# A change to a kernel

A Trainium2 kernel in Tile. Each change is traced through the code before it is run; then its result is given, and at the end why.

## The inputs

From the reference program:

~~~python
D_MODEL = 1024
BATCH = 1
SEQ = 512
DEPTH = 1
MEM_LEN = 256
HG_HEADS = 4
HG_KEY_DIM = 128
HG_VAL_DIM = 128
HG_CHUNK = 64
HG_QK = HG_HEADS * HG_KEY_DIM
HG_V = HG_HEADS * HG_VAL_DIM
SB_HEADS = 8
SB_HEAD_DIM = 64
SB_W = SB_HEADS * SB_HEAD_DIM
SB_BLOCK = 128
XA_HEADS = 4
XA_HEAD_DIM = D_MODEL // XA_HEADS
XA_W = XA_HEADS * XA_HEAD_DIM
N_GROUPS = 4
EXPERTS_PER_GROUP = 4
N_EXPERTS = N_GROUPS * EXPERTS_PER_GROUP
TOP_K_INNER = 2
EXPERT_FF = 512
IN_SPLITS = (HG_QK, HG_QK, HG_V, HG_V, SB_W, SB_W, SB_W, D_MODEL, D_MODEL)
N_IN = HG_QK * 2 + HG_V * 2 + SB_W * 3 + D_MODEL * 2
LN_EPS = 1e-5
RMS_EPS = 1e-6
DN_ALPHA = (2 * DEPTH) ** 0.25
DN_BETA = (8 * DEPTH) ** -0.25
kernel_name = "hybrid_hgrn2_stickbreaking_hmoe_deepnorm"
_drawn_inputs = setup_inputs
def setup_inputs(seed: int = 0) -> dict:
    key = jax.random.key(seed)
    ks = jax.random.split(key, 32)
    f32 = jnp.float32
    def nrm(k, shape, scale):
        return jax.random.normal(k, shape, f32) * scale
    def gain(k, shape):
        return jnp.ones(shape, f32) + 0.02 * jax.random.normal(k, shape, f32)
    return {
        "x": nrm(ks[0], (BATCH, SEQ, D_MODEL), 1.0),
        "mem": nrm(ks[1], (BATCH, MEM_LEN, D_MODEL), 1.0),
        "ln_in_g": gain(ks[2], (D_MODEL,)),
        "ln_in_b": nrm(ks[3], (D_MODEL,), 0.02),
        "w_in": nrm(ks[4], (DEPTH, D_MODEL, N_IN), D_MODEL ** -0.5),
        "hg_lb_logits": nrm(ks[5], (DEPTH + 1, HG_QK), 0.1),
        "hg_norm_g": gain(ks[6], (DEPTH, HG_VAL_DIM)),
        "w_branch_a": nrm(ks[7], (DEPTH, HG_V, D_MODEL), HG_V ** -0.5 * DN_BETA),
        "w_branch_b": nrm(ks[8], (DEPTH, SB_W, D_MODEL), SB_W ** -0.5 * DN_BETA),
        "w_mix_out": nrm(ks[9], (DEPTH, D_MODEL, D_MODEL), D_MODEL ** -0.5 * DN_BETA),
        "ln1_g": gain(ks[10], (DEPTH, D_MODEL)),
        "ln1_b": nrm(ks[11], (DEPTH, D_MODEL), 0.02),
        "xa_wq": nrm(ks[12], (DEPTH, D_MODEL, XA_W), D_MODEL ** -0.5),
        "xa_wk": nrm(ks[13], (DEPTH, D_MODEL, XA_W), D_MODEL ** -0.5),
        "xa_wv": nrm(ks[14], (DEPTH, D_MODEL, XA_W), D_MODEL ** -0.5 * DN_BETA),
        "xa_wo": nrm(ks[15], (DEPTH, XA_W, D_MODEL), XA_W ** -0.5 * DN_BETA),
        "ln2_g": gain(ks[16], (DEPTH, D_MODEL)),
        "ln2_b": nrm(ks[17], (DEPTH, D_MODEL), 0.02),
        "router_wg": nrm(ks[18], (DEPTH, D_MODEL, N_GROUPS), D_MODEL ** -0.5),
        "router_bg": nrm(ks[19], (DEPTH, N_GROUPS), 0.01),
        "router_we": nrm(ks[20], (DEPTH, D_MODEL, N_EXPERTS), D_MODEL ** -0.5),
        "router_be": nrm(ks[21], (DEPTH, N_EXPERTS), 0.01),
        "moe_w1": nrm(ks[22], (DEPTH, N_EXPERTS, D_MODEL, EXPERT_FF), D_MODEL ** -0.5),
        "moe_w3": nrm(ks[23], (DEPTH, N_EXPERTS, D_MODEL, EXPERT_FF), D_MODEL ** -0.5),
        "moe_w2": nrm(ks[24], (DEPTH, N_EXPERTS, EXPERT_FF, D_MODEL), EXPERT_FF ** -0.5 * DN_BETA),
        "ln3_g": gain(ks[25], (DEPTH, D_MODEL)),
        "ln3_b": nrm(ks[26], (DEPTH, D_MODEL), 0.02),
    }
def setup_inputs(seed=0):
    import zlib
    import numpy as np
    out = dict(_drawn_inputs(seed))
    spreads = {}
    factors = {'hg_lb_logits': 4.735,
     'hg_norm_g': 27.669,
     'router_bg': 22.019,
     'router_be': 34.094,
     'ln3_g': 21.811,
     'ln3_b': 21.869}
    for name, (base, spread) in spreads.items():
        noise = np.random.default_rng([zlib.crc32(name.encode()), seed]).standard_normal(out[name].shape)
        drawn = base * np.exp(spread * noise) if base else spread * noise
        out[name] = __import__('jax').numpy.asarray(drawn.astype(out[name].dtype))
    for name, factor in factors.items():
        out[name] = (out[name] * factor).astype(out[name].dtype)
    return out
~~~

## The kernel

This version passes the check below. Parts that the changes do not touch are left out, as marked.

~~~python
from contextlib import ExitStack
import concourse.bass as bass
import concourse.tile as tile
from concourse import mybir
from concourse._compat import with_exitstack
F32 = mybir.dt.float32
F32R = mybir.dt.float32r
BF = mybir.dt.bfloat16
I8 = mybir.dt.int8
I32 = mybir.dt.int32
AF = mybir.ActivationFunctionType
ALU = mybir.AluOpType
AX = mybir.AxisListType
P = 128
T = 512
NT = 4
D = 1024
ALPHA = 2.0 ** 0.25
WARM = 14
class Weights:
    def __init__(self, nc, ahead):
        self.nc, self.ahead = nc, ahead
        self.other = ()
        self.src, self.raw_free, self.raw, self.parts = [], [], {}, {}
        self.out_free, self.own = [], {}
        self.loaded = self.split = 0
        self.limit = 1 << 30
    def add(self, ap):
        self.src.append(ap)
        return len(self.src) - 1
    def buffers(self, raw=(), out=()):
        self.raw_free += raw
        self.out_free += out
        self.load()
    def load(self):
        while self.raw_free and self.loaded < len(self.src):
            ap, buf = self.src[self.loaded], self.raw_free.pop(0)
# ... lines 38 to 40 left out
    def prepare(self, upto):
        while self.split <= min(upto, self.limit, len(self.src) - 1):
# ... lines 43 to 45 left out
            hi, lo = self.own[j] = self.out_free.pop(0)
            raw = self.raw.pop(j)
            self.nc.scalar.copy(hi, raw)
            eng = self.nc.gpsimd if j in self.other else self.nc.vector
            eng.tensor_tensor(lo, raw, hi.bitcast(F32), op=ALU.subtract)
            n = self.src[j].shape[-1]
            self.parts[j] = tuple(a.rearrange("p (k n) -> p k n", n=n) for a in (hi, lo))
            self.split += 1
            self.raw_free.append(raw)
# ... lines 55 to 58 left out
    def done(self, j):
        del self.parts[j]
        self.out_free.append(self.own.pop(j))
@with_exitstack
def tile_kernel(ctx, tc, x, mem, ln_in_g, ln_in_b, w_in, hg_lb_logits, hg_norm_g, w_branch_a, w_branch_b,
                w_mix_out, ln1_g, ln1_b, xa_wq, xa_wk, xa_wv, xa_wo, ln2_g, ln2_b,
                router_wg, router_bg, router_we, router_be, moe_w1, moe_w3, moe_w2, ln3_g, ln3_b, out):
    nc = tc.nc
    ctx.enter_context(tc.manual_schedule())
    pp = ctx.enter_context(tc.tile_pool(name="pp", bufs=1))
    ps = ctx.enter_context(tc.tile_pool(name="ps", bufs=4, space=bass.MemoryType.PSUM))
# ... lines 70 to 72 left out
    W = Weights(nc, 2)
    def block(w, c0, nk):
        return [W.add(w[2 * q * P:(2 * q + 2) * P, c0:c0 + 512].rearrange("(k p) n -> p k n", p=P))
# ... lines 76 to 84 left out
    q_v.append(block(xa_wv, 512, 8))
    q_wo = [block(xa_wo, c, 8) for c in (0, 512)]
    q_w1, q_w3, q_w2 = {}, {}, {}
    for e in range(17):
        if e < 16:
            q_w1[e], q_w3[e] = block(moe_w1[0, e], 0, 8), block(moe_w3[0, e], 0, 8)
        if e > 0:
            q_w2[e - 1] = [W.add(moe_w2[0, e - 1, k * P:(k + 1) * P].rearrange("(k p) n -> p k n", p=P))
                           for k in range(4)]
    def acc():
        return ps.tile([P, 512], F32, tag="acc", name=nc.get_next_instruction_name() + "_acc")
    def msp():
        return ps.tile([P, 512], F32, tag="ms", name=nc.get_next_instruction_name() + "_ms")
    def slot(i, shape, dt=F32, name=None):
        return pp.tile(shape, dt, tag=f"slot{i}", name=name)
    def work(name, shape, dt=F32, bufs=2):
        return pp.tile(shape, dt, tag=name, bufs=bufs, name=nc.get_next_instruction_name() + name)
    xres = pp.tile([P, NT, D], F32, name="xres")
    nc.sync.dma_start(xres[:, 0], x[0:P])
    def row_bcast(ap, n):
        return bass.AP(tensor=ap.tensor, offset=ap.offset, ap=[[0, P], [1, n]])
    gb_in = pp.tile([P, 2, D], F32, tag="gb", name="gb_in")
    for i, v in enumerate((ln_in_g, ln_in_b)):
        nc.sync.dma_start(gb_in[:, i], row_bcast(v, D))
    def load_gb(g, b):
        t = pp.tile([P, 2, D], F32, tag="gb", name=nc.get_next_instruction_name() + "gb")
        nc.gpsimd.dma_start(t[:, 0], row_bcast(g, D))
        nc.gpsimd.dma_start(t[:, 1], row_bcast(b, D))
        return t[:, 0], t[:, 1]
    raws = pp.tile([P, 4, 1024], F32, name="raws")
    outs = pp.tile([P, 4, 2, 1024], F32R, name="outs")
    W.buffers([raws[:, i] for i in range(2)], [(outs[:, i, 0], outs[:, i, 1]) for i in range(4)])
    nc.sync.dma_start(xres[:, 1], x[P:2 * P])
    W.buffers([raws[:, i] for i in (2, 3)])
    for t in (2, 3):
        nc.sync.dma_start(xres[:, t], x[t * P:(t + 1) * P])
    ident = pp.tile([P, P], F32, name="ident")
# ... lines 122 to 124 left out
    mhalf = pp.tile([P, 16], F32, name="mhalf")
# ... lines 126 to 130 left out
    def split(hi, lo, src):
        nc.scalar.copy(hi, src)
        nc.vector.tensor_tensor(lo, src, hi.bitcast(F32), op=ALU.subtract)
# ... lines 134 to 143 left out
    def begin(gen, wait=0):
        side.append([gen, wait])
# ... lines 146 to 150 left out
    def half_stats(xt, st, i):
        nc.vector.bn_stats(st[:, i], xt[:, i * 512:(i + 1) * 512])
    def ln_stats(xt, st=None):
        if st is None:
            st = work("bnst", [P, 2, 6])
            half_stats(xt, st, 0)
        half_stats(xt, st, 1)
        mv = work("bnmv", [P, 4], bufs=4)
        nc.vector.bn_aggr(mv[:, 0:2], st.rearrange("p a b -> p (a b)"))
# ... lines 160 to 167 left out
    def transposed(xt, hi, lo, t, nk=8, reverse=False):
        for q in range(nk // 4):
            p = msp()
# ... lines 171 to 175 left out
            split(hi[q][:, :, t * P:(t + 1) * P], lo[q][:, :, t * P:(t + 1) * P], pv)
# ... lines 177 to 180 left out
    def natural(qs, xh, xl, evac, tiles=range(NT), before=None):
        accs = [acc() for t in tiles]
        for qi, j in enumerate(qs):
            if before:
                before(qi)
            w = W.get(j)
# ... lines 187 to 191 left out
            W.done(j)
    def natural_major(qss, xh, xl, evac, before=None):
        for t in range(NT):
            if before:
                before(t)
            for c, qs in enumerate(qss):
                a = acc()
                for qi, j in enumerate(qs):
                    piece(a, qi, len(qs), W.get(j), lambda k: xh(k, t), lambda k: xl(k, t))
                    if t == NT - 1:
                        W.done(j)
# ... lines 203 to 205 left out
    def trans(qs, xh, xl, evac, n=T):
        accs = [acc() for m in range(4)]
        for qi, j in enumerate(qs):
            wh, wl = W.get(j)
            for m, a in enumerate(accs):
# ... lines 211 to 217 left out
            W.done(j)
    def trans_major(qs, xh, xl, evac):
        ws = [W.get(j) for j in qs]
        for m in range(4):
            a = acc()
            for qi, (wh, wl) in enumerate(ws):
# ... lines 224 to 229 left out
        for j in qs:
            W.done(j)
    hTh = [slot(i, [P, 4, T], F32R, name=f"hTh{i}") for i in (0, 1)]
    hTl = [slot(i + 2, [P, 4, T], F32R, name=f"hTl{i}") for i in (0, 1)]
    def cols(ts):
        return lambda k, t: ts[k // 4][:, k % 4, t * P:(t + 1) * P]
    def rows(ts):
# ... lines 237 to 249 stand in the diff
        nc.gpsimd.tensor_scalar(sm[:, 5:6], sm[:, 3:4], sm[:, 4:5], 1.0 / D, op0=ALU.add, op1=ALU.mult)
        nc.gpsimd.tensor_scalar(sm[:, 6:7], sm[:, 5:6], 1e-5, None, op0=ALU.add)
        rsqrt(sm[:, 7:8], sm[:, 6:7])
    def act_normalise(xt, sm, gb):
        nc.vector.scalar_tensor_tensor(xt, xt, sm[:, 2:3], gb[0], op0=ALU.add, op1=ALU.mult)
        nc.vector.scalar_tensor_tensor(xt, xt, sm[:, 7:8], gb[1], op0=ALU.mult, op1=ALU.add)
    def entry():
        gb = gb_in[:, 0], gb_in[:, 1]
        W.prepare(q_i[0])
        transposed(xres[:, 0], hTh, hTl, 0)
        W.prepare(q_i[1])
        mv = ln_stats(xres[:, 1])
        W.prepare(q_i[3])
        normalise(xres[:, 1], mv, gb)
        sm = act_mean(xres[:, 2])
        yield 4
        transposed(xres[:, 1], hTh, hTl, 1, reverse=True)
        act_std(xres[:, 2], sm)
        act_normalise(xres[:, 2], sm, gb)
        sm = act_mean(xres[:, 3])
        act_std(xres[:, 3], sm)
        yield 3
        transposed(xres[:, 2], hTh, hTl, 2)
        act_normalise(xres[:, 3], sm, gb)
        yield 4
        transposed(xres[:, 3], hTh, hTl, 3, reverse=True)
    warm = msp()
    for i in range(WARM):
        nc.tensor.matmul(warm[:, 0:P], ident, ident, start=True, stop=True)
    layer_norm(xres[:, 0], (gb_in[:, 0], gb_in[:, 1]))
    lbl = pp.tile([P, 2, 4], F32, name="lbl")
    for r in range(2):
        nc.gpsimd.dma_start(lbl[:, r], hg_lb_logits[r].rearrange("(h p) -> p h", p=P))
    normg = pp.tile([P, P], F32, name="normg")
    nc.gpsimd.dma_start(normg, row_bcast(hg_norm_g, P))
# ... lines 285 to 287 left out
    masks = pp.tile([P, 2, 7, 64], I8, name="masks")
# ... lines 289 to 298 left out
    lb = pp.tile([P, 8], F32, name="lb")
    lbm = pp.tile([P, 4], F32, name="lbm")
# ... lines 301 to 306 left out
    nc.vector.tensor_scalar(lb[:, 4:8], lb[:, 0:4], -1.0, 1.0, op0=ALU.mult, op1=ALU.add)
    FF = slot(5, [P, 4, T], name="hgF")
    K = slot(7, [P, 4, T], name="hgK")
# ... lines 310 to 323 stand in the diff
    tots = slot(6, [P, 2048], name="hgtot")
    tot = {1: FF.rearrange("p h t -> p (h t)")}
    o_ = 0
    for lv in range(1, 8):
        n = 2048 >> lv
# ... lines 329 to 334 stand in the diff
        for h in range(4):
            p = msp()
            for c in range(4):
                s = slice(c * P, (c + 1) * P)
# ... lines 339 to 344 left out
        def strided(x, offset, dims):
            x = x[:, 0:1]
            return bass.AP(tensor=x.tensor, offset=x.offset + offset, ap=[list(x.ap[0])] + dims)
# ... lines 348 to 354 stand in the diff
                    nc.scalar.copy(keys[r].rearrange("p v (b u i) -> p v b u i", u=2, i=m)[:, :, :, w],
                                   kv[:, :, w, :, w])
            yield 2
            for r in range(2):
                p = msp()
                for hh in range(2):
                    for c in range(2):
                        qs = Q[:, 2 * r + hh, 2 * c * P:(2 * c + 2) * P]
                        nc.tensor.matmul(p[:, (2 * hh + c) * P:(2 * hh + c + 1) * P],
                                         keys[r][:, 2 * hh + c],
# ... lines 365 to 383 left out
        tc_ = pp.tile([P, 16], F32, name="tchunk")
# ... lines 385 to 389 left out
        for c in range(4):
            s = slice(c * P, (c + 1) * P)
            if c < 3:
# ... lines 393 to 399 stand in the diff
                hs = slice(h * P, (h + 1) * P)
                nc.tensor.matmul(o[:, hs], ST[:, h, c], V[:, c, hs], start=True, stop=c == 0)
                if c:
                    nc.tensor.matmul(o[:, hs], Q[:, h, s], S[:, hs], start=False, stop=True)
            yield 1
            if c < 3:
                dsp = msp()
# ... lines 407 to 413 stand in the diff
                        nc.vector.tensor_copy(S2[:, hs], dsp[:, hs])
                    else:
# ... lines 416 to 428 stand in the diff
            yield 4
            transposed(on, [oTa_h], [oTa_l], c, nk=4)
            yield 1
    begin(hgrn())
    QS = slot(11, [P, 4, T], name="sbQ")
# ... lines 434 to 440 stand in the diff
                                normg[:, None, :].to_broadcast([P, 4, P]), op=ALU.mult)
    natural(q_g, cols(hTh), cols(hTl), ev_g)
    trans(q_qs, rows(hTh), rows(hTl), lambda m, a: nc.scalar.copy(QS[:, m], a))
    trans(q_ks, rows(hTh), rows(hTl), lambda m, a: nc.scalar.copy(KS[:, m], a))
    natural(q_vs, cols(hTh), cols(hTl), lambda t, a: nc.scalar.copy(VS[:, t], a))
    Y = [pp.tile([P, 4, T], F32, tag="gb", name="ya0"), None]
    trans(q_ga[0], rows(hTh), rows(hTl), lambda m, a: nc.scalar.activation(Y[0][:, m], a, AF.Sigmoid))
# ... lines 448 to 451 left out
    sbk = pp.tile([P, 2, T + 1], F32, name="sbk")
    def stick():
        items = [(pr, e, b) for pr in range(4) for e in range(2) for b in range(4)]
        AT, wts, o = {}, {}, {}
        def weights(pr, e, b):
            es = slice(64 * e, 64 * e + 64)
            n = (b + 1) * P
# ... lines 459 to 467 stand in the diff
            nc.scalar.activation(kt[:, ev], zt[:, ev], AF.Sigmoid, scale=-0.125)
            if b > 0:
                nc.scalar.activation(kt[:, od], zt[:, od, ::-1], AF.Sigmoid, scale=-0.125)
# ... lines 471 to 474 left out
            nc.gpsimd.affine_select(be[:, d], be[:, d], pattern=[[2 * w - 1, P]], compare_op=ALU.is_gt, fill=0.0,
                                    base=0, channel_multiplier=1 - 2 * w)
            nc.vector.tensor_tensor_scan(rest[:, :n][:, ::-1], kp[:, n:0:-1], kp[:, n:0:-1], 1.0, ALU.mult,
# ... lines 478 to 481 left out
            wts[pr, e, b] = be
        def turn(pr, e, b):
            if b == 0:
                AT[pr, e] = slot((4, 7)[e], [P, 4, T], name=f"sbAT{pr}{e}")
            be = wts.pop((pr, e, b))
            n = (b + 1) * P
            tp = msp()
            for j in range(b + 1):
                nc.tensor.transpose(tp[:, j * P:(j + 1) * P], be[:, j * P:(j + 1) * P], ident)
            nc.scalar.copy(AT[pr, e][:, :b + 1, b * P:n], tp[:, :n].rearrange("p (j n) -> p j n", n=P))
        def values(pr, e):
            h = 2 * pr + e
            es = slice(64 * e, 64 * e + 64)
            if e == 0:
                o[pr] = msp()
# ... lines 497 to 512 left out
    trans(q_ga[1], rows(hTh), rows(hTl), lambda m, a: nc.scalar.activation(Y[1][:, m], a, AF.Sigmoid))
    for cb in range(2):
        trans(q_ba[cb], lambda k: oTa_h[:, k], lambda k: oTa_l[:, k],
              lambda m, a: nc.vector.tensor_tensor(Y[cb][:, m], Y[cb][:, m], a, op=ALU.mult))
    gt = [slot(5 + cb, [P, 4, T], name=f"gateb{cb}") for cb in range(2)]
# ... lines 518 to 523 stand in the diff
    nc.gpsimd.dma_start(memt, mem.rearrange("(t p) d -> p t d", p=P))
    def turned(o, i):
        o, i = (x.rearrange("p (c w n) -> p c w n", w=2, n=P) for x in (o, i))
        return (o[:, :, 0], i[:, :, 0]), (o[:, :, 1], i[:, :, 1, ::-1])
    for cb in range(2):
        def ev_b(m, a):
# ... lines 530 to 532 left out
            for (hi, x), (lo, _) in zip(turned(mTh[cb][:, m], g), turned(mTl[cb][:, m], g)):
                split(hi, lo, x)
        trans_major(q_bb[cb], lambda k: oTb_h[:, k], lambda k: oTb_l[:, k], ev_b)
    gb1 = load_gb(ln1_g, ln1_b)
    def residual(cb):
        def ev(t, a):
            s = xres[:, t, cb * 512:(cb + 1) * 512]
            nc.vector.scalar_tensor_tensor(s, s, ALPHA, a, op0=ALU.mult, op1=ALU.add)
# ... lines 541 to 551 left out
    def ev_mix1(c, t, a):
        residual(1)(t, a)
        layer_norm(xres[:, t], gb1)
# ... lines 555 to 559 left out
    def x1_side():
        yield 8
        for t in range(NT):
            transposed(xres[:, t], x1h, x1l, t)
# ... lines 564 to 576 left out
    def project_q(hp):
# ... lines 578 to 582 left out
        trans(q_xq[hp], rows(x1h), rows(x1l), ev_q)
    PT = {}
    xt, ex = {}, {}
    def scores(h, tp):
        s = msp()
        for u in range(2):
            t = 2 * tp + u
            for kk in range(2):
                mm3(s[:, u * 256:(u + 1) * 256], qT[h][:, 0, kk, t * P:(t + 1) * P],
                    qT[h][:, 1, kk, t * P:(t + 1) * P], KX[h // 2][:, 0, h % 2 * 2 + kk],
                    KX[h // 2][:, 1, h % 2 * 2 + kk], kk == 0, kk == 1)
# ... lines 594 to 600 stand in the diff
                                 accum_out=mx[:, 4 + u:5 + u])
        nc.vector.reciprocal(mx[:, 6:8], mx[:, 4:6])
        for u in range(2):
            us = slice(u * 256, (u + 1) * 256)
            nc.vector.tensor_scalar(x[:, us], x[:, us], mx[:, 6 + u:7 + u], None, op0=ALU.mult)
    def turn(h, tp):
        if tp == 0:
            xt[h] = [msp(), msp()]
        x = ex.pop((h, tp))
        for u in range(2):
            t = 2 * tp + u
            for mc in range(2):
                nc.tensor.transpose(xt[h][mc][:, t * P:(t + 1) * P], x[:, u * 256 + mc * P:u * 256 + (mc + 1) * P],
                                    ident)
# ... lines 615 to 622 stand in the diff
        o = msp()
        cs = slice(h % 2 * 256 + vc * P, h % 2 * 256 + (vc + 1) * P)
        for mc in range(2):
            mm3(o, VX[h // 2][:, 0, mc, cs], VX[h // 2][:, 1, mc, cs], *PT[h][mc], mc == 0, mc == 1)
# ... lines 627 to 633 left out
    def ring(tags):
        for i in tags:
            r = slot(i, [P, 2, D], name=f"ring{i}")
            rings[i] = [r[:, 0], r[:, 1]]
            W.buffers(rings[i])
    rings, attended = {}, []
    def cross_start():
        for h, part in ((0, scores), (0, turn), (1, scores)):
            for tp in range(2):
                part(h, tp)
                yield 2
    def cross_rest():
        for h, part in ((0, attend), (1, turn), (2, scores), (1, attend), (2, turn), (3, scores), (2, attend),
# ... lines 647 to 650 left out
            if part is attend:
                attended.append(h)
# ... lines 653 to 656 left out
    rw = pp.tile([P, 8, 20], F32, name="rw")
    nc.gpsimd.dma_start(rw[:, :, 0:4], router_wg[0].rearrange("(k p) n -> p k n", p=P))
    nc.gpsimd.dma_start(rw[:, :, 4:20], router_we[0].rearrange("(k p) n -> p k n", p=P))
    rbias = pp.tile([P, 20], F32, name="rbias")
    nc.gpsimd.dma_start(rbias[:, 0:4], row_bcast(router_bg, 4))
    nc.gpsimd.dma_start(rbias[:, 4:20], row_bcast(router_be, 16))
    gb_p = pp.tile([P, 2, 8], F32, name="gb_p")
    for i, v in enumerate((ln2_g, ln2_b)):
# ... lines 665 to 675 left out
    st2 = pp.tile([P, NT, 2, 6], F32, name="st2")
    def ev_wo0(t, a):
        residual(0)(t, a)
        half_stats(xres[:, t], st2[:, t], 0)
# ... lines 680 to 686 stand in the diff
        yield 2
        p = msp()
        for k in range(8):
            nc.tensor.matmul(p[:, 0:40], ones, wgb[:, k].rearrange("p a n -> p (a n)"), start=k == 0, stop=k == 7)
        nc.vector.tensor_scalar(rcon[:, 0], p[:, 0:20], -1.0, None, op0=ALU.mult)
        nc.vector.tensor_tensor(rcon[:, 1], p[:, 20:40], rbias, op=ALU.add)
    def before_wo(qi):
        while qi not in attended:
# ... lines 695 to 707 stand in the diff
        for d in shape:
            n *= d
        w = n if dt != BF else n // 2
# ... lines 711 to 719 left out
    slots_b = take([P], BF)
    nc.gpsimd.iota(slots_b, pattern=[[1, P]], base=1, channel_multiplier=0, allow_small_or_imprecise_dtypes=True)
    ones_b = take([P], BF)
    nc.gpsimd.memset(ones_b, 1.0)
    tri_b = take([P], BF)
# ... lines 725 to 731 left out
    x2T = {}
    x2d = tc.dram_tile([T, D], F32, name="x2d")
    NE = 16
    Mb = take([NT, NE], BF)
# ... lines 736 to 738 left out
    C = take([5, 2, NT, NE], BF)
    gates = take([3, 2, NT])
    logits = take([NT, 5, 4])
# ... lines 742 to 754 stand in the diff
            rtp[t] = msp()
        for k in range(4 * q, 4 * q + 4):
            nc.tensor.matmul(rtp[t][:, 0:20], x2T[t, q][:, k % 4], wgb[:, k, 0], start=k == 0, stop=k == 7)
    def route_x2(t, eng):
# ... lines 759 to 766 stand in the diff
        nc.vector.scalar_tensor_tensor(L, rcon[:, 0], mv[:, 0:1], rtp[t][:, 0:20], op0=ALU.mult, op1=ALU.add)
        nc.vector.scalar_tensor_tensor(L, L, mv[:, 3:4], rcon[:, 1], op0=ALU.mult, op1=ALU.add)
    def experts(x):
        return x.rearrange("p t (j k) -> p t j k", k=4)
# ... lines 771 to 777 stand in the diff
            if i < 3:
                nc.vector.tensor_tensor(A[:, :, :, i, i + 1:4], L[:, :, :, i + 1:4],
                                        L[:, :, :, i:i + 1].to_broadcast([P, n, 5, 3 - i]), op=ALU.is_gt)
        nc.vector.tensor_reduce(R.rearrange("p t j i -> p (t j i)"), A.rearrange("p t j i k -> p (t j i) k"),
# ... lines 782 to 787 left out
    def route_place(ts):
        p = msp()
# ... lines 790 to 811 left out
    def gather0(t, q):
        if t == 0:
            xg0.append(acc())
        for k in range(4):
            c = (4 * q + k) * P
            nc.tensor.matmul(xg0[q][:, k * P:(k + 1) * P], xres[:, t, c:c + P], oh0[:, t],
                             start=t == 0 and k == 0, stop=t == NT - 1 and k == 3)
    def sums(o, items):
        for i, (r, t, k) in enumerate(items):
# ... lines 821 to 861 left out
    gparts = take([3, 2 * NT], BF)
    all_rt = [(r, t) for t in range(NT) for r in range(2)]
    def gather(e):
        nc.gpsimd.indirect_dma_start(out=xy, out_offset=None, in_=x2d[:, :],
# ... lines 866 to 872 left out
    def route_second(t):
# ... lines 874 to 879 left out
        if t > 0:
            ts = slice(t // 2 * 2, t + 1)
# ... lines 882 to 893 left out
    def ev_wo(c, t, a):
        residual(1)(t, a)
        mvs[t] = ln_stats(xres[:, t], st2[:, t])
        if t == 1:
            extra = slot(t, [P, 2, D], F32R, name="extra")
            W.buffers((), [(extra[:, 0], extra[:, 1])])
        elif t < NT - 1:
            ring([t])
        if t == 2:
            W.limit = q_w1[0][1]
# ... lines 904 to 917 left out
    W.limit, W.ahead = len(W.src), 4
    W.prepare(q_w1[0][3])
# ... lines 920 to 923 left out
    xt, gb, mv = xres[:, t], gb2, mvs[t]
    nc.vector.scalar_tensor_tensor(xt, xt, mv[:, 0:1], gb[0], op0=ALU.subtract, op1=ALU.mult)
    route_logits(t)
    route_choose(slice(t, t + 1))
    nc.vector.scalar_tensor_tensor(xt, xt, mv[:, 3:4], gb[1], op0=ALU.mult, op1=ALU.add)
    nc.scalar.dma_start(x2d[t * P:(t + 1) * P], xt)
    route_place(slice(t, t + 1))
    gather0(3, 0)
    gather0(3, 1)
    W.limit, W.ahead = len(W.src), 4
    W.prepare(q_w1[0][1])
# ... lines 935 to 941 stand in the diff
    f1, c1 = fl.rearrange("p a b -> p (a b)"), cum.rearrange("p a b -> p (a b)")
    def count_tokens():
        p = counts[0] = msp()
        for t in range(NT):
            nc.tensor.matmul(p[:, 0:NE], ones_b, Mb[:, t], start=t == 0, stop=t == NT - 1)
    counts = [None]
    def count_blocks():
        nc.vector.tensor_tensor(fl, counts[0][:, 0:NE, None].to_broadcast([P, NE, 3]), bv, op=ALU.is_gt)
        nc.vector.tensor_reduce(cum[:, 0, 0:1], f1, op=ALU.add, axis=AX.X)
# ... lines 951 to 958 stand in the diff
        for i, v in enumerate((ev, bv)):
            nc.vector.tensor_tensor(w, hit, v.rearrange("p a b -> p (a b)")[:, None, :].to_broadcast([P, 8, 48]),
                                    op=ALU.mult)
# ... lines 962 to 968 left out
    def scatter(y, idx):
        nc.gpsimd.indirect_dma_start(out=yd[:, :], out_offset=bass.IndirectOffsetOnAxis(ap=idx, axis=0),
                                     in_=y, in_offset=None, compute_op=ALU.add)
    def one_block():
        nc.vector.tensor_copy(more[:, 0:1], listed[:, 0, 0:1])
        e = nc.sync.value_load(more[0:1, 0:1], min_val=0, max_val=NE - 1)
# ... lines 975 to 981 stand in the diff
        nc.vector.tensor_reduce(po[:, 0:4], t3[:, 0], op=ALU.add, axis=AX.XY)
        nc.vector.tensor_scalar(po[:, 0:4], po[:, 0:4], listed[:, 1, 0:1], None, op0=ALU.subtract)
        cb = work("oh2", [P, NT, 5], BF, bufs=1)
        for i, n in ((0, 2), (2, 3)):
            for k in range(n):
                nc.vector.tensor_tensor(t3[:, k].rearrange("p t r e -> p r t e"), C[:, i + k],
                                        eq[:, None, None, :].to_broadcast([P, 2, NT, NE]), op=ALU.mult)
# ... lines 989 to 995 stand in the diff
        for t in range(NT):
            nc.tensor.matmul(p[:, 0:5], oh[:, t], cb[:, t], start=t == 0, stop=t == NT - 1)
        ix = work("obx", [P, 2], I32, bufs=1)
        nc.vector.tensor_reduce(po[:, 8:9], p[:, 0:2], op=ALU.add, axis=AX.X)
        nc.vector.tensor_scalar(ix[:, 0:1], po[:, 8:9], 4096.0, None, op0=ALU.add)
        nc.vector.tensor_reduce(po[:, 4:5], p[:, 2:5], op=ALU.add, axis=AX.X)
        out_rows(ix[:, 1:2], po[:, 8:9], po[:, 9:10])
        nc.gpsimd.memset(xo, 0.0)
        nc.gpsimd.indirect_dma_start(out=xo, out_offset=None, in_=x2d[:, :],
                                     in_offset=bass.IndirectOffsetOnAxis(ap=ix[:, 0:1], axis=0),
                                     bounds_check=T - 1, oob_is_err=False)
        for q in range(2):
            p = acc()
            for i in range(4):
                nc.tensor.transpose(p[:, i * P:(i + 1) * P], xo[:, (4 * q + i) * P:(4 * q + i + 1) * P], ident)
            nc.scalar.copy(xoT[:, q * 512:(q + 1) * 512], p)
# ... lines 1012 to 1021 left out
        for w in (moe_w1, moe_w3):
            a = acc()
            for q in range(4):
                b = fetch(dyn(w, 2 * q * P, (2 * q + 2) * P))
                for kk in range(2):
                    k = 2 * q + kk
# ... lines 1028 to 1040 stand in the diff
            b = fetch(dyn(moe_w2, k * P, (k + 1) * P))
# ... lines 1042 to 1049 stand in the diff
    told = msp()
    route_base(t)
    route_told(slice(2, 4))
    def tell():
# ... lines 1054 to 1067 left out
    gbr = pp.tile([P, 2, D], F32, tag="gb", name="ringgb")
    scratch = [gbr[:, 0], gbr[:, 1], xres[:, 2], xres[:, 3]]
    def turn_in(e):
        t, xg = xgT, xy
        for q in range(2):
            p = msp()
# ... lines 1074 to 1077 left out
    hT = {}
    def up(e, qs):
        a = acc()
        for qi, j in enumerate(qs):
            piece(a, qi, 4, W.get(j), lambda k: xgT[:, 0, k], lambda k: xgT[:, 1, k])
            W.done(j)
            tick()
# ... lines 1085 to 1091 stand in the diff
        if e == 0:
            finish()
            nc.scalar.activation(sl, a, AF.Silu)
        nc.vector.tensor_tensor(sl, sl, b, op=ALU.mult)
        return sl
    def turn_hidden(e, h):
# ... lines 1098 to 1106 stand in the diff
            wh, wl = W.get(j)
            for n in range(2):
                ns = slice(n * 512, (n + 1) * 512)
                mm3(a[n], hh[:, k * P:(k + 1) * P], hl[:, k * P:(k + 1) * P], wh[:, 0, ns], wl[:, 0, ns], k == 0,
# ... lines 1111 to 1116 stand in the diff
        for n in range(2):
            nc.scalar.activation(ys[:, n * 512:(n + 1) * 512], a[n], AF.Copy, scale=gate[:, e:e + 1])
        scatter(ys, sidx[:, e:e + 1])
    for e in range(NE):
        if e == NE - 1:
            W.ahead = 2
        h = hidden(e)
        if e == 0:
            more_blocks()
            W.buffers(scratch[1:])
            begin(tell_gates())
        if e + 1 < NE:
            turn_in(e + 1)
        if e + 2 < NE:
            gather(e + 2)
        if 0 < e < NE - 1:
# ... lines 1133 to 1152 stand in the diff
        yh[e], yl[e] = b[:, 0], b[:, 1]
        for n in range(2):
            nc.scalar.activation(yh[e][:, n], a[n], AF.Copy, scale=gate[:, e:e + 1])
            nc.vector.scalar_tensor_tensor(yl[e][:, n], a[n], gate[:, e:e + 1], yh[e][:, n].bitcast(F32),
                                           op0=ALU.mult, op1=ALU.subtract)
    def combine(e, t, o, start, stop):
        for n in range(2):
            nc.tensor.matmul(o[n], own[e][:, t * P:(t + 1) * P], yh[e][:, n], start=start, stop=False)
            nc.tensor.matmul(o[n], own[e][:, t * P:(t + 1) * P], yl[e][:, n], start=False, stop=stop)
# ... lines 1162 to 1181 stand in the diff
            zn = z[:, n * T:(n + 1) * T]
            nc.vector.scalar_tensor_tensor(zn, os[t][n], 1.0, zn, op0=ALU.mult, op1=ALU.add, accum_out=s[:, n:n + 1])
        nc.vector.tensor_scalar(s[:, 2:3], s[:, 0:1], s[:, 1:2], -1.0 / D, op0=ALU.add, op1=ALU.mult)
        nc.scalar.activation(sq, z, AF.Square, bias=s[:, 2:3], accum_out=s[:, 3:4])
# ... lines 1186 to 1197 stand in the diff
_OUTS = [((1, 512, 1024), 'float32')]
def kernel(**inputs):
    import numpy as _np
# ... lines 1201 to 1206 left out
    for name in _INS:
        a = _np.ascontiguousarray(inputs[name])
        arrays[f"in_{name}_dram"] = a
        args.append(nc.dram_tensor(f"in_{name}_dram", a.shape, _mybir.dt.from_np(a.dtype), kind="ExternalInput").ap())
    for i, (shape, dtype) in enumerate(_OUTS):
        dt = _mybir.dt.from_np(_np.dtype(dtype))
        args.append(nc.dram_tensor(f"out_{i}_dram", shape, dt, kind="ExternalOutput").ap())
# ... lines 1214 to 1218 left out
~~~

## The check

Each version is built for the chip and then run in the instruction-level simulator with its race detector on. The run must end, and the outputs must be finite and agree with the reference within bounds. A version can fail by a data race, a semaphore race, a deadlock, NaN or inf, wrong values, a read of memory that it has not written, or a refusal by the build. The simulator fills memory that was never written with NaN and refuses most reads of bytes that still belong to an earlier tile. Tile gives a tile its slot at its first write; tiles of one tag take their slots in the order in which the code first writes them, while other ready work may be reordered; a deadlock over slots is found when the kernel is built.

## Change 1, to the kernel above

~~~diff
--- before.py
+++ after.py
@@ -237,13 +237,13 @@
         return lambda k: ts[k // 4][:, k % 4]
     V = slot(4, [P, NT, 512], name="hgV")
     def act_mean(xt):
-        junk, sm = work("w2k", [P, 512], bufs=7), work("bnmv8", [P, 8])
+        junk, sm = work("w2k", [P, 512], bufs=5), work("bnmv8", [P, 8])
         for i in range(2):
             nc.scalar.activation(junk, xt[:, i * 512:(i + 1) * 512], AF.Copy, accum_out=sm[:, i:i + 1])
         nc.vector.tensor_scalar(sm[:, 2:3], sm[:, 0:1], sm[:, 1:2], -1.0 / D, op0=ALU.add, op1=ALU.mult)
         return sm
     def act_std(xt, sm):
-        junk = work("w2k", [P, 512], bufs=7)
+        junk = work("w2k", [P, 512], bufs=5)
         for i in range(2):
             nc.scalar.activation(junk, xt[:, i * 512:(i + 1) * 512], AF.Square, bias=sm[:, 2:3],
                                  accum_out=sm[:, 3 + i:4 + i])
@@ -310,14 +310,14 @@
     Q = slot(8, [P, 4, T], name="hgQ")
     ST = slot(9, [P, 4, 4, P], name="hgST")
     def ev_f(h, a):
-        sg = work("w2k", [P, T], bufs=7)
+        sg = work("w2k", [P, T], bufs=5)
         nc.scalar.activation(sg, a, AF.Sigmoid)
         nc.vector.tensor_scalar(FF[:, h], sg, lb[:, 4 + h:5 + h], lb[:, h:h + 1], op0=ALU.mult, op1=ALU.add)
         nc.vector.tensor_scalar(K[:, h], FF[:, h], -1.0, 1.0, op0=ALU.mult, op1=ALU.add)
     trans(q_f, rows(hTh), rows(hTl), ev_f)
     trans(q_q, rows(hTh), rows(hTl), lambda h, a: nc.scalar.copy(Q[:, h], a))
     yd = tc.dram_tile([T + P, D], F32, name="yd")
-    zero = work("w2k", [P, T], bufs=7)
+    zero = work("w2k", [P, T], bufs=5)
     nc.gpsimd.memset(zero, 0.0)
     for n in range(2):
         nc.gpsimd.dma_start(yd[T:, n * T:(n + 1) * T], zero)
@@ -329,6 +329,7 @@
         tot[1 << lv] = tots[:, o_:o_ + n]
         o_ += n
     G = slot(10, [P, NT, 512], name="hgG")
+    wx = pp.tile([P, 2, T], F32, name="wx")
     oTa_h = oTa_l = None
     def hgrn():
         nonlocal oTa_h, oTa_l
@@ -348,7 +349,7 @@
         for lv in range(7):
             m = 1 << lv
             nb = 64 // m
-            keys = [work("w2k", [P, 4, P], bufs=7) for r in range(2)]
+            keys = [wx[:, r].rearrange("p (v n) -> p v n", n=P) for r in range(2)]
             for r in range(2):
                 kv = K[:, 2 * r:2 * r + 2].rearrange("p h (c w b u i) -> p (h c) w b u i", c=2, w=2, u=2, i=m)
                 for w in range(2):
@@ -393,7 +394,7 @@
                 kn = msp()
                 for h in range(4):
                     nc.tensor.transpose(kn[:, h * P:(h + 1) * P], K[:, h, s], ident)
-                ks = work("w2k", [P, 512], bufs=7)
+                ks = work("w2k", [P, 512], bufs=5)
                 nc.scalar.copy(ks, kn)
             o = msp()
             for h in range(4):
@@ -407,7 +408,7 @@
                 for h in range(4):
                     hs = slice(h * P, (h + 1) * P)
                     nc.tensor.matmul(dsp[:, hs], ks[:, hs], V[:, c, hs], start=True, stop=True)
-                S2 = work("w2k", [P, 512], bufs=7)
+                S2 = work("w2k", [P, 512], bufs=5)
                 for h in range(4):
                     hs = slice(h * P, (h + 1) * P)
                     if c == 0:
@@ -416,13 +417,13 @@
                         nc.vector.scalar_tensor_tensor(S2[:, hs], S[:, hs], tcv[:, h, c:c + 1], dsp[:, hs],
                                                        op0=ALU.mult, op1=ALU.add)
                 S = S2
-            sq = work("w2k", [P, 512], bufs=7)
+            sq = work("w2k", [P, 512], bufs=5)
             nc.scalar.activation(sq, o, AF.Square)
             ss = work("hgss", [P, 12])
             nc.vector.tensor_reduce(ss[:, 0:4], sq.rearrange("p (h v) -> p h v", v=P), op=ALU.add, axis=AX.X)
             nc.vector.tensor_scalar(ss[:, 4:8], ss[:, 0:4], 1.0 / P, 1e-6, op0=ALU.mult, op1=ALU.add)
             rsqrt(ss[:, 8:12], ss[:, 4:8])
-            on = work("w2k", [P, 512], bufs=7)
+            on = work("w2k", [P, 512], bufs=5)
             nc.vector.tensor_tensor(on.rearrange("p (h v) -> p h v", v=P), o.rearrange("p (h v) -> p h v", v=P),
                                     ss[:, 8:12, None].to_broadcast([P, 4, P]), op=ALU.mult)
             nc.vector.tensor_tensor(on, on, G[:, c], op=ALU.mult)
@@ -434,7 +435,7 @@
     KS = slot(12, [P, 4, T], name="sbK")
     VS = slot(13, [P, NT, 512], name="sbV")
     def ev_g(t, a):
-        sg = work("w2k", [P, T], bufs=7)
+        sg = work("w2k", [P, T], bufs=5)
         nc.scalar.activation(sg, a, AF.Sigmoid)
         nc.vector.tensor_tensor(sg, a, sg, op=ALU.mult)
         nc.vector.tensor_tensor(G[:, t].rearrange("p (h v) -> p h v", v=P), sg.rearrange("p (h v) -> p h v", v=P),
@@ -459,9 +460,9 @@
             d = slice(b * P, n)
             z = msp()
             nc.tensor.matmul(z[:, :n], QS[es, pr, d], KS[es, pr, 0:n], start=True, stop=True)
-            be = work("w2k", [P, T], bufs=7)
+            be = work("w2k", [P, T], bufs=5)
             kp = sbk[:, b % 2]
-            rest = work("w2k", [P, T], bufs=7)
+            rest = wx[:, b % 2]
             nc.scalar.activation(be[:, :n], z[:, :n], AF.Sigmoid, scale=0.125)
             kt, zt, bt, rt = (x.rearrange("p (c n) -> p c n", n=P) for x in (kp[:, :T], z, be, rest))
             ev, od = slice(0, b + 1, 2), slice(1, b + 1, 2)
@@ -518,6 +519,7 @@
     for cb in range(2):
         trans(q_gb[cb], rows(hTh), rows(hTl), lambda m, a: nc.scalar.activation(gt[cb][:, m], a, AF.Sigmoid))
     finish()
+    W.buffers([sbk.rearrange("p a n -> p (a n)")[:, 0:D]])
     mTh = [slot(i, [P, 4, T], F32R, name=f"mTh{i}") for i in (4, 11)]
     mTl = [slot(i, [P, 4, T], F32R, name=f"mTl{i}") for i in (7, 12)]
     memt = slot(0, [P, 2, D], name="memt")
@@ -594,7 +596,7 @@
         mx = work("xamx", [P, 8], bufs=4)
         nc.vector.tensor_reduce(mx[:, 0:2], s.rearrange("p (u m) -> p u m", u=2), op=ALU.max, axis=AX.X)
         nc.vector.tensor_scalar(mx[:, 2:4], mx[:, 0:2], -1.0 / 16, None, op0=ALU.mult)
-        x = ex[h, tp] = work("w2k", [P, 512], bufs=7)
+        x = ex[h, tp] = wx[:, tp]
         for u in range(2):
             us = slice(u * 256, (u + 1) * 256)
             nc.scalar.activation(x[:, us], s[:, us], AF.Exp, bias=mx[:, 2 + u:3 + u], scale=1.0 / 16,
@@ -615,8 +617,8 @@
         if tp == 1:
             PT[h] = []
             for mc in range(2):
-                hi = work("w2k", [P, T], F32R, bufs=7)
-                lo = work("w2k", [P, T], F32R, bufs=7)
+                hi = work("w2k", [P, T], F32R, bufs=5)
+                lo = work("w2k", [P, T], F32R, bufs=5)
                 split(hi, lo, xt[h][mc])
                 PT[h].append((hi, lo))
     def attend(h, vc):
@@ -680,7 +682,7 @@
     wgb = pp.tile([P, 8, 2, 20], F32, name="wgb")
     rcon = pp.tile([P, 2, 20], F32, name="rcon")
     def route_consts():
-        ones = work("w2k", [P, P], bufs=7)
+        ones = work("w2k", [P, P], bufs=5)
         nc.gpsimd.memset(ones, 1.0)
         for i in range(2):
             nc.vector.tensor_tensor(wgb[:, :, i], rw, gb_p[:, i, :, None].to_broadcast([P, 8, 20]), op=ALU.mult)
@@ -695,13 +697,14 @@
             tick()
         if qi == 3:
             finish()
+            W.buffers([wx.rearrange("p a n -> p (a n)")])
             begin(route_consts())
     W.limit = q_wo[1][-1]
     W.other = q_w1[0] + q_w3[0][1::2]
     natural(q_wo[0], oc(0), oc(1), ev_wo0, before=before_wo)
     s8 = slot(8, [P, 2, D], name="s8")
     room = [s8[:, 0], rw.rearrange("p k n -> p (k n)"),
-            sbk.rearrange("p a n -> p (a n)")]
+            s8[:, 1]]
     used = [0, 0, 0]
     def take(shape, dt=F32, where=0):
         n = 1
@@ -742,13 +745,13 @@
     rank = take([NT, 5, 4], where=1)
     gexp = take([NT, 6], where=1)
     oh_b = [take([NT, P], BF, where=2) for r in range(2)]
-    xy = s8[:, 1]
+    xy = xres[:, 0]
     rtp = {}
     def route_in(t, q):
         p = msp()
         for i in range(4):
             nc.tensor.transpose(p[:, i * P:(i + 1) * P], xres[:, t, (4 * q + i) * P:(4 * q + i + 1) * P], ident)
-        x2T[t, q] = work("w2k", [P, 4, P], bufs=7)
+        x2T[t, q] = work("w2k", [P, 4, P], bufs=5)
         nc.scalar.copy(x2T[t, q].rearrange("p k n -> p (k n)"), p)
     def route_scores(t, q):
         if q == 0:
@@ -759,8 +762,11 @@
         normalise(xres[:, t], mvs[t], gb2)
         eng.dma_start(x2d[t * P:(t + 1) * P], xres[:, t])
     def route_base(t):
-        nc.scalar.mul(xy, xres[:, t], ALPHA)
-        nc.gpsimd.dma_start(yd[t * P:(t + 1) * P], xy)
+        for n in range(2):
+            ns = slice(n * T, (n + 1) * T)
+            z = work("w2k", [P, T], bufs=5)
+            nc.scalar.mul(z, xres[:, t, ns], ALPHA)
+            nc.gpsimd.dma_start(yd[t * P:(t + 1) * P, ns], z)
     def route_logits(t):
         mv = mvs[t]
         L = logits[:, t].rearrange("p j k -> p (j k)")
@@ -771,7 +777,7 @@
     def route_choose(ts):
         L, R = logits[:, ts], rank[:, ts]
         n = L.shape[1]
-        A = work("w2k", [P, n, 5, 4, 4], bufs=7)
+        A = work("w2k", [P, n, 5, 4, 4], bufs=5)
         for i in range(4):
             nc.vector.tensor_tensor(A[:, :, :, i, 0:i + 1], L[:, :, :, 0:i + 1],
                                     L[:, :, :, i:i + 1].to_broadcast([P, n, 5, i + 1]), op=ALU.is_ge)
@@ -935,7 +941,7 @@
     xgT = slot(3, [P, 2, 8, P], F32R, name="xgT")
     for q in range(2):
         split(xgT[:, 0, 4 * q:4 * q + 4], xgT[:, 1, 4 * q:4 * q + 4], xg0[q].rearrange("p (k n) -> p k n", n=P))
-    W.buffers([xres[:, u] for u in range(2)])
+    W.buffers([xres[:, 1]])
     ev, bv, fl, cum = (blk[:, i] for i in range(4))
     nc.gpsimd.iota(ev, pattern=[[1, NE], [0, 3]], base=0, channel_multiplier=0, allow_small_or_imprecise_dtypes=True)
     nc.gpsimd.iota(bv, pattern=[[0, NE], [P, 3]], base=P, channel_multiplier=0, allow_small_or_imprecise_dtypes=True)
@@ -951,8 +957,8 @@
         nc.vector.tensor_copy(more[:, 8:9], cum[:, 0, 0:1])
     def list_blocks():
         nc.vector.tensor_tensor_scan(c1, f1, f1, 0.0, ALU.add, ALU.bypass)
-        w = work("w2k", [P, 8, 48], bufs=7)
-        hit = work("w2k", [P, 8, 48], bufs=7)
+        w = work("w2k", [P, 8, 48], bufs=5)
+        hit = work("w2k", [P, 8, 48], bufs=5)
         nc.vector.tensor_tensor(hit, c1[:, None, :].to_broadcast([P, 8, 48]),
                                 nth[:, :, None].to_broadcast([P, 8, 48]), op=ALU.is_equal)
         nc.vector.tensor_tensor(hit, hit, f1[:, None, :].to_broadcast([P, 8, 48]), op=ALU.mult)
@@ -975,7 +981,7 @@
         eq = pp.tile([P, NE], F32, name="ob_eq", tag="rtL", bufs=2)
         nc.vector.tensor_scalar(eq, iota16, listed[:, 0, 0:1], None, op0=ALU.is_equal)
         xo, xoT, *g2 = scratch
-        t3 = work("w2k", [P, 3, NT, 2, NE], bufs=7)
+        t3 = work("w2k", [P, 3, NT, 2, NE], bufs=5)
         po = work("ob64", [P, 64], bufs=1)
         nc.vector.tensor_tensor(t3[:, 0].rearrange("p t r e -> p r t e"), pm,
                                 eq[:, None, None, :].to_broadcast([P, 2, NT, NE]), op=ALU.mult)
@@ -989,7 +995,7 @@
             for k in range(n):
                 nc.vector.tensor_reduce(po[:, 16:20], t3[:, k], op=ALU.add, axis=AX.XY)
                 nc.vector.tensor_copy(cb[:, :, i + k], po[:, 16:20])
-        oh = work("w2k", [P, NT, P], BF, bufs=7)
+        oh = work("w2k", [P, NT, P], BF, bufs=5)
         for t in range(NT):
             nc.vector.tensor_scalar(oh[:, t], slots_b, po[:, t:t + 1], None, op0=ALU.is_equal)
         p = msp()
@@ -1028,13 +1034,12 @@
                     nc.tensor.matmul(a, xoT[:, k * P:(k + 1) * P], b[:, kk * 512:(kk + 1) * 512], start=k == 0,
                                      stop=k == 7)
             hs.append(a)
-        h = work("w2k", [P, T], bufs=7)
+        h, ht = xo[:, 0:T], xo[:, T:]
         nc.scalar.activation(h, hs[0], AF.Silu)
         nc.vector.tensor_tensor(h, h, hs[1], op=ALU.mult)
         p = msp()
         for i in range(4):
             nc.tensor.transpose(p[:, i * P:(i + 1) * P], h[:, i * P:(i + 1) * P], ident)
-        ht = work("w2k", [P, T], bufs=7)
         nc.scalar.copy(ht, p)
         a = [acc(), acc()]
         for k in range(4):
@@ -1042,8 +1047,8 @@
             for j in range(2):
                 nc.tensor.matmul(a[j], ht[:, k * P:(k + 1) * P], b[:, j * 512:(j + 1) * 512], start=k == 0, stop=k == 3)
         for j in range(2):
-            nc.scalar.activation(xo[:, j * 512:(j + 1) * 512], a[j], AF.Copy, scale=po[:, 4:5])
-        scatter(xo, ix[:, 1:2])
+            nc.scalar.activation(xoT[:, j * 512:(j + 1) * 512], a[j], AF.Copy, scale=po[:, 4:5])
+        scatter(xoT, ix[:, 1:2])
         nx = work("ob64", [P, 64], bufs=1)
         nc.vector.tensor_copy(nx[:, 0:14].rearrange("p (a b) -> p a b", a=2), listed[:, :, 1:8])
         nc.vector.tensor_copy(listed[:, :, 0:7], nx[:, 0:14].rearrange("p (a b) -> p a b", a=2))
@@ -1085,7 +1090,7 @@
         return a
     def hidden(e):
         a = up(e, q_w1[e])
-        sl = work("w2k", [P, T], bufs=7)
+        sl = work("w2k", [P, T], bufs=5)
         if e > 0:
             nc.scalar.activation(sl, a, AF.Silu)
         b = up(e, q_w3[e])
@@ -1098,9 +1103,9 @@
         p = msp()
         for i in range(4):
             nc.tensor.transpose(p[:, i * P:(i + 1) * P], h[:, i * P:(i + 1) * P], ident)
-        hT[e] = (work("w2k", [P, T], F32R, bufs=7), work("w2k", [P, T], F32R, bufs=7))
+        hT[e] = (work("w2k", [P, T], F32R, bufs=5), work("w2k", [P, T], F32R, bufs=5))
         split(*hT[e], p)
-    def down(e, last=False):
+    def down(e, last=False, after=None):
         a = [acc(), acc()]
         hh, hl = hT.pop(e)
         for k, j in enumerate(q_w2[e]):
@@ -1111,6 +1116,8 @@
                     k == 3)
             W.done(j)
             tick()
+            if after:
+                after(k)
         if last:
             return a
         ys = gbr[:, 0]
@@ -1133,20 +1140,20 @@
             down(e - 1)
         if e < NE - 1:
             turn_hidden(e, h)
-    iota_t = work("w2k", [P, T], bufs=7)
+    free = [b for b in W.raw_free if not any(b is h for h in rings[2])]
+    iota_t = free.pop()[:, 0:T]
     nc.gpsimd.iota(iota_t, pattern=[[1, T]], base=-4096, channel_multiplier=0, allow_small_or_imprecise_dtypes=True)
     own = {}
     def owners(e):
-        own[e] = work("w2k", [P, T], F32R, bufs=7)
+        own[e] = work("w2k", [P, T], F32R, bufs=5)
         nc.vector.tensor_scalar(own[e], iota_t, tok[:, e:e + 1], None, op0=ALU.is_equal)
     owners(NE - 2)
     owners(NE - 1)
-    free = [b for b in W.raw_free if not any(b is h for h in rings[2])]
     gs, zs = free[0:2], free[2:6]
-    for i, v in enumerate((ln3_g, ln3_b)):
-        nc.sync.dma_start(gs[i], row_bcast(v, D))
     for t in range(NT):
         nc.sync.dma_start(zs[t], yd[t * P:(t + 1) * P])
+        if t < 2:
+            nc.sync.dma_start(gs[t], row_bcast((ln3_g, ln3_b)[t], D))
     yh, yl = {}, {}
     def gated(e, a):
         b = slot(3 if e < NE - 1 else 2, [P, 2, 2, T], F32R, name=f"yg{e}")
@@ -1162,20 +1169,21 @@
     a = down(NE - 2, True)
     turn_hidden(NE - 1, h)
     gated(NE - 2, a)
-    a = down(NE - 1, True)
-    os = [[msp(), msp()], [msp(), msp()], [acc(), acc()]]
-    for t in range(3):
+    os = {}
+    def begin_tile(t):
+        os[t] = [msp(), msp()] if t < 2 else [acc(), acc()]
         combine(NE - 2, t, os[t], True, False)
+    a = down(NE - 1, True, lambda k: begin_tile(k - 1) if k > 0 else None)
     gated(NE - 1, a)
-    os.append([acc(), acc()])
     st = pp.tile([P, NT, 8], F32, name="st3")
     sq = free.pop()
     ys = [free.pop() for t in range(NT)]
-    def send(t):
-        nc.sync.dma_start(out[t * P:(t + 1) * P], ys[t])
+    def shifted(t, rows=slice(0, D)):
+        nc.vector.scalar_tensor_tensor(ys[t][:, rows], ys[t][:, rows], st[:, t, 5:6], gs[1][:, rows], op0=ALU.mult,
+                                       op1=ALU.add)
     for t in range(NT):
         if t == NT - 1:
-            combine(NE - 2, t, os[t], True, False)
+            begin_tile(t)
         combine(NE - 1, t, os[t], False, True)
         z, s, y = zs[t], st[:, t], ys[t]
         for n in range(2):
@@ -1186,12 +1194,17 @@
         nc.gpsimd.tensor_scalar(s[:, 4:5], s[:, 3:4], 1.0 / D, 1e-5, op0=ALU.mult, op1=ALU.add)
         rsqrt(s[:, 5:6], s[:, 4:5])
         nc.vector.scalar_tensor_tensor(y, z, s[:, 2:3], gs[0], op0=ALU.add, op1=ALU.mult)
-        if t:
+        if 0 < t < NT - 1:
             nc.scalar.mul(ys[t - 1], ys[t - 1], st[:, t - 1, 5:6])
             nc.gpsimd.tensor_tensor(ys[t - 1], ys[t - 1], gs[1], op=ALU.add)
-            send(t - 1)
-    nc.vector.scalar_tensor_tensor(y, y, s[:, 5:6], gs[1], op0=ALU.mult, op1=ALU.add)
-    send(NT - 1)
+        elif t == NT - 1:
+            shifted(t - 1)
+        if t:
+            nc.sync.dma_start(out[(t - 1) * P:t * P], ys[t - 1])
+    for n in range(2):
+        half = slice(n * T, (n + 1) * T)
+        shifted(t, half)
+        nc.sync.dma_start(out[t * P:, half], y[:, half])
 _INS = ['x', 'mem', 'ln_in_g', 'ln_in_b', 'w_in', 'hg_lb_logits', 'hg_norm_g', 'w_branch_a', 'w_branch_b',
         'w_mix_out', 'ln1_g', 'ln1_b', 'xa_wq', 'xa_wk', 'xa_wv', 'xa_wo', 'ln2_g', 'ln2_b', 'router_wg',
         'router_bg', 'router_we', 'router_be', 'moe_w1', 'moe_w3', 'moe_w2', 'ln3_g', 'ln3_b']
~~~

### Trace

1. The hunks, in order.
- `act_mean`, `act_std`, `ev_f`, `zero`, `ks`, `S2`, `sq`, `on`, `ev_g`, `be`, `hi` and `lo` of turn, `route_consts`, `route_in`, `route_choose`, `list_blocks`, `t3`, `oh`, `sl`, `hT`, `own`: tag `w2k` goes from 7 slots to 5.
- `wx`, [P, 2, 512] F32, is new. It holds hgrn's `keys`, stick's `rest` and the cross-attention `x`, then becomes a raw weight buffer.
- `sbk[:, 0:D]` becomes a raw buffer. `room[2]` moves from `sbk` to `s8[:, 1]`.
- `xy` moves from `s8[:, 1]` to `xres[:, 0]`. `route_base` stages through two `w2k` halves. Only `xres[:, 1]` goes to `W`.
- `one_block`: `h, ht` are halves of `xo`; the result goes to `xoT`.
- Tail: `iota_t` comes from `free`, the `zs`/`gs` loads are interleaved, `down` gets `after`, the combines of `NE - 2` start inside the last `down`, and the output lines change.

2. Space. Two `w2k` slots fewer is -2 x 2048 B per partition; `wx` is 2 x 512 x 4 = +4096 B. The net is zero.

3. `keys`. Each level writes `wx[:, r]`, yields, and reads it in the matmuls. Does level lv+1 overwrite level lv too early? The writes of the next trip follow the reads in program order on one tile, so Tile orders write after read. Could `rest` from stick fall between a write and its read? Levels 0 to 6 run before hgrn's chunk loop, and stick is defined after several projections. The line that begins stick and the body of the side runner are left out. The printed order points to no overlap, but does not prove it.

4. `rest = wx[:, b % 2]`. It is written over `[:n]` by the scan, through the same slices as before. Its consumer lies in left-out lines before `wts[pr, e, b] = be`, and `rest` is not stored anywhere, so its life ends within one call. Consecutive b alternate halves, and Tile orders reuse. Closed.

5. `x = ex[h, tp] = wx[:, tp]`. Is a probability tile overwritten before its transposes? `cross_start` runs scores(0,0), (0,1), turn(0,0), (0,1), scores(1,0), (1,1). `cross_rest` runs attend 0, turn 1, scores 2, attend 1, turn 2, scores 3. Every scores(h+1) follows turn(h), which pops both halves. The name still points at the right bytes. After `finish()` at `qi == 3` the last turn has been issued, so the load into `wx` has only earlier readers to wait for.

6. `w2k` slots in hgrn and cross-attention, counting tiles whose last reader comes later in program order. In hgrn at S2(c+1): S(c) and S2(c+1) give 2. While `on` waits through `yield 4`: S and `on` give 2. In turn: `hi` and `lo` for two mc gives 4, and attend(h) precedes turn(h+1) in the printed list. All fit 5. In stick, `be` lives from weights to turn; the lookahead is in left-out lines. Likewise the order of `route_in` and `route_scores`: two tiles per t, so two t in flight plus `A` would be exactly 5. Neither can be counted fully from the printed lines.

7. `w2k` at the end. After the loop e = 15 holds `h` (1) and hT[14] (2). `owners` adds 2: total 5. `down(NE - 2, True)` reads hT[14] for the last time, then `turn_hidden(NE - 1, h)` reads `h` and asks for 2: two `own`, two hT[15], 4. With `iota_t` still in the tag the 5 would be 6 and would block; its move to `free` removes that. During the loop, hT[e-1] (2) plus `sl` is 3 and `down(e - 1)` comes before `turn_hidden(e, h)`. Closed.

8. `xy = xres[:, 0]`. Could a gather land before the last reader of x2 tile 0? The old code gave `xres[:, 0]` to weight loads at `W.buffers`, so nothing after that line reads it as x2. In the old code `route_base` wrote `xy` too, so gather(1) had to follow every `route_base` for turn_in(1) to be right; the last one is `route_base(t)` after `told`. The gather is ordered after the earlier readers of the same bytes. Rows the gather may skip hold finite x2 values, not unwritten memory. Closed.

9. `room[2] = s8[:, 1]` has 1024 words; `oh_b` takes 2 x 256. `xy` has left those bytes, so nothing printed clashes. `sbk[:, 0:D]` cuts 1026 to 1024, the width of a raw buffer, and comes after `finish()` of stick. Closed as far as printed.

10. `route_base` writes T columns twice, covering 0:512 and 512:1024. Both halves come from `xres[:, t, ns]`, and each `z` is released by its DMA. `yd` is a Tile DRAM tile, so later scatters wait. Closed.

11. `one_block`. `h` overwrites `xo[:, 0:T]`: the transposes of all 8 column blocks of `xo` came first, into `xoT`. `ht` takes the other half. The final activation writes `xoT` after the w1/w3 matmuls have read it, while the w2 matmuls read `ht` in `xo`. `scatter(xoT, …)` sends the new name. The later `W.buffers(scratch[1:])` reuses `gbr[:, 1]` after the scatter's read, by Tile's tracking. Closed.

12. `free`. Demand was 2 + 4 + 1 + 4 = 11 and is now 12 with `iota_t`. Supply gains `sbk` and `wx` and loses `xres[:, 0]`: +1. Does the changed rotation alter how many ring-2 buffers are free at that point? With `ahead = 2`, about six of the last eight w2 pieces still sit in raw buffers. Which ones is not settled, as some `ring` calls are left out. One short would only make `ys[3]` equal `zs[3]`, an in-place elementwise update after the square has read z. Two short would be harmful. Since `free` is nonempty only once all loads are issued, no load will take `iota_t`. Mostly closed.

13. PSUM in the tail. k = 1, 2, 3 call begin_tile(0), (1), (2). Tag `ms`: os[0], os[1] use 4 of 4 after the hT[15] transposes' bank is released by split. Tag `acc`: down(15) holds 2, os[2] takes 2, a(14) having been read by `gated`. begin_tile(3) comes after `gated(NE - 1, a)`, so its two banks get free. Groups open together sit in separate banks, so `first_mm`'s clearing of its bank, as the Trainium skill's PSUM page states, touches no other group. `yh[14]` and `own[14]` are written before k = 1.

14. Output. t = 1 and 2 scale tiles 0 and 1 and send them; t = 3 applies `shifted(2)` and sends tile 2; after the loop `t` is 3 and two halves of tile 3 go out. `st[:, t, 5:6]` is set by `rsqrt` beforehand, and ln3 gain and bias are `gs[0]`, `gs[1]` as loaded. All operands are SBUF F32 on VectorE, which is legal.

15. Weighing. No printed line shows a fault. The riskiest new access is the five-slot `w2k` at the end, closed by `iota_t = free.pop()[:, 0:T]` and by `down` preceding `turn_hidden`. What remains open is a slot deadlock in the left-out stick or router order, then the identity of the buffers in `free`. The forecast is a pass.

Verdict before the run: it passes the check (chance of passing: 74 in 100).

### Result

The version passed the check.

## Why change 1 passed

A near version deadlocked:

~~~text
DeadlockException: Deadlock detected!
Tile I-7763w2k_7764 (needed by I-7765, InstTensorScalarPtr from kernel.py::1146) is waiting for a slot of tag 'w2k' of pool 'pp' (bufs=5); all of that tag's slots are held by I-7683w2k_7684, I-7685w2k_7686, I-7719w2k_7720, I-7757w2k_7758, I-7760w2k_7761.
If the tiles on a line above must be live at the same time, raise bufs= for their tag or give some of them another tag.
  line 1219, in kernel: with _tile.TileContext(nc) as tc:
~~~

From that version to this one (the hunks that bear on the fault; 4 others are left out):

~~~diff
--- before.py
+++ after.py
@@ -1139,5 +1141,6 @@
         if e < NE - 1:
             turn_hidden(e, h)
-    iota_t = work("w2k", [P, T], bufs=5)
+    free = [b for b in W.raw_free if not any(b is h for h in rings[2])]
+    iota_t = free.pop()[:, 0:T]
     nc.gpsimd.iota(iota_t, pattern=[[1, T]], base=-4096, channel_multiplier=0, allow_small_or_imprecise_dtypes=True)
     own = {}
@@ -1147,10 +1150,9 @@
     owners(NE - 2)
     owners(NE - 1)
-    free = [b for b in W.raw_free if not any(b is h for h in rings[2])]
     gs, zs = free[0:2], free[2:6]
-    for i, v in enumerate((ln3_g, ln3_b)):
-        nc.sync.dma_start(gs[i], row_bcast(v, D))
     for t in range(NT):
         nc.sync.dma_start(zs[t], yd[t * P:(t + 1) * P])
+        if t < 2:
+            nc.sync.dma_start(gs[t], row_bcast((ln3_g, ln3_b)[t], D))
     yh, yl = {}, {}
     def gated(e, a):
~~~

The place most likely to break is tag `w2k`, cut to 5 slots, at the end of the expert loop. When `owners(NE - 1)` runs, four tiles still have a later reader: the pair `hT[14]`, held for `down(NE - 2, True)`, `h`, held for `turn_hidden(NE - 1, h)`, and `own[14]`, held for the combines. `own[15]` is the fifth and fits.

The near version also had `iota_t = work("w2k", [P, T], bufs=5)`, which both `owners` calls read. That makes `own[15]` the sixth. The message lists five holders and a waiting `InstTensorScalarPtr`. By id order they are likely the `hT[14]` pair (I-7683, I-7685), `h` (I-7719), `iota_t` (I-7757) and `own[14]` (I-7760), with I-7763 being `own[15]`. No slot can free: under `tc.manual_schedule()` VectorE stands at `own[15]`, and the `lo` parts of the later w2 pieces that `down(NE - 2, True)` needs are written after it on VectorE, so the matmuls and transposes that would release `hT[14]`, `h` and `own[14]` cannot finish, and `own[15]` is what `iota_t` waits for.

In this version `iota_t = free.pop()[:, 0:T]` takes a spent raw weight buffer, so the demand is 5. `turn_hidden(NE - 1, h)` then asks for two tiles after `down(NE - 2, True)` has read `hT[14]` and its own transposes have read `h`: two `own`, two new, 4.

The rule that a tag's tiles wait until a slot is released comes from the message and the stated Tile behaviour. The near version yields no program.

The trace in hindsight. The forecast was right. Step 7 decided it: its count of 6 with `iota_t` left in the tag is what the near version's message shows, as five holders and one waiting tile, and its count of 5 agrees with the pass. The 6 holds at `owners(NE - 1)` only: at `turn_hidden(NE - 1, h)`, which the step names just before, `iota_t` would have no later reader.

Step 14 is false in "All operands are SBUF F32 on VectorE": tiles 0 and 1 go through `nc.scalar.mul` and `nc.gpsimd.tensor_tensor`; of the final scale and shift, only `shifted` is on VectorE.

Steps 3, 4, 6, 8, 9 and 12 leaned on left-out lines. The pass settles that five slots suffice for the stick and router order of step 6, and that any shortage in `free` did no harm to the checked values. It does not say which buffers `free` holds. Nothing about the chip is settled.

To carry over. When a tag's `bufs` is cut in straight code under `tc.manual_schedule()` (outside `tc.If` and `tc.For_i` blocks), count at each new request in code order the tiles whose last reader is written later, including helper constants such as `iota_t`, and compare the total plus the new tile with `bufs`.
